# A change to a kernel

A Trainium2 kernel in raw Bass. Each change is traced through the code before it is run; then its result is given, and at the end why.

## The inputs

From the reference program:

~~~python
D_MODEL = 1024
BATCH = 1
SEQ = 512
DEPTH = 2
A_HEADS = 8
HEAD_DIM = 64
A_WIDTH = A_HEADS * HEAD_DIM
IDX_HEADS = 4
IDX_DIM = 64
TOPK_MAX = 256
Q_BLOCK = 128
ATTN_SCALE = HEAD_DIM ** -0.5
IDX_SCALE = (IDX_DIM ** -0.5) * (IDX_HEADS ** -0.5)
ROPE_THETA = 500000.0
ROT_DIM = HEAD_DIM // 4
B_HEADS = 4
B_DK = 32
B_DV = 64
B_KWIDTH = B_HEADS * B_DK
B_VWIDTH = B_HEADS * B_DV
GATE_RANK = 16
GATE_TAU = 16.0
CHUNK = 64
POOL_WINDOWS = (2, 4, 8, 16)
C_GROUPS = 4
C_GROUP_DIM = 64
C_WIDTH = C_GROUPS * C_GROUP_DIM
MIX_WIDTH = A_WIDTH + B_VWIDTH + C_WIDTH
SPLIT_SIZES = (
    A_WIDTH, A_WIDTH, A_WIDTH,
    IDX_HEADS * IDX_DIM, IDX_DIM, IDX_HEADS,
    B_KWIDTH, B_KWIDTH, B_VWIDTH, B_VWIDTH,
    GATE_RANK,
    C_WIDTH,
)
IN_WIDTH = sum(SPLIT_SIZES)
D_FF = 2816
CONV_WIDTH = 3
EPS = 1e-6
DEPTH_2 = 4
GRID_W = 64
CTX_LEN = 256
N_MIXERS = 3
MIX_WIDTH_2 = D_MODEL
A_HEADS_2 = 16
A_KV_HEADS = 4
A_GROUP = A_HEADS_2 // A_KV_HEADS
WIN_H = 8
WIN_W = 16
def setup_inputs(seed=0):
    out = dict(first_inputs(seed))
    for name, value in second_inputs(seed + 1).items():
        if name != "x":
            out[name + "_2"] = value
    return out
def setup_inputs(seed=0):
    import zlib
    import numpy as np
    out = dict(_drawn_inputs(seed))
    spreads = {}
    factors = {'b_gate': 8.0,
     'gla_norm_g': 5.83,
     'conv_b': 6.623,
     'final_norm_g': 2.865,
     'norm_g_2': 8.0,
     'ada_b_2': 7.922,
     'a_q_g_2': 8.0,
     'a_k_g_2': 8.0,
     'b_q_g_2': 8.0,
     'b_k_g_2': 8.0,
     'b_rpb_2': 8.0,
     'c_q_g_2': 8.0,
     'c_k_g_2': 8.0,
     'c_lam_q1_2': 64.0,
     'c_lam_k1_2': 64.0,
     'c_lam_q2_2': 7.657,
     'c_lam_k2_2': 8.0,
     'c_subln_g_2': 8.0}
    for name, (base, spread) in spreads.items():
        noise = np.random.default_rng([zlib.crc32(name.encode()), seed]).standard_normal(out[name].shape)
        drawn = base * np.exp(spread * noise) if base else spread * noise
        out[name] = __import__('jax').numpy.asarray(drawn.astype(out[name].dtype))
    for name, factor in factors.items():
        out[name] = (out[name] * factor).astype(out[name].dtype)
    return out
~~~

## The kernel

This version passes the check below. Parts that the changes do not touch are left out, as marked.

~~~python
from contextlib import ExitStack, contextmanager
import numpy as np
import concourse.bass as bass
from concourse import mybir
ALU = mybir.AluOpType
ACT = mybir.ActivationFunctionType
AX_X = mybir.AxisListType.X
F32 = mybir.dt.float32
F32R = mybir.dt.float32r
I32 = mybir.dt.int32
ds = bass.ds
P = 128
D = 1024
KD = D // P
S = 512
CTX = 256
N = S + CTX
# ... lines 18 to 50 left out
C_ID, C_ONE, C_ALL = 0, P, 2 * P
# ... lines 52 to 63 left out
GRID, ROWS = 64, S // 64
R_ADA, R_G, R_QG, R_KG, R_SUB, R_ALL = np.cumsum([0, 24, 8, 1, 1, 1]).tolist()
R_ALL = whole(R_ALL)
class Turns:
    def __init__(self, nc):
        free = sorted(nc.free_semaphores)
        self.halves = free[:len(free) // 2], free[len(free) // 2:]
        self.count = 0
    def next(self):
        self.count += 1
        return self.halves[self.count % 2]
# ... lines 75 to 82 left out
def sbuf(nc, mem, name, shape, dtype=F32):
    return mem.enter_context(nc.sbuf_tensor(f"{name}_{nc.next_id()}", shape, dtype))
class Chain:
    def __init__(self, engine, sem):
        self.engine, self.sem, self.n = engine, sem, 0
# ... lines 88 to 106 left out
def split_high(nc, act, M, WS, pos, j, loaded, high, multiplied, per_slot):
# ... lines 108 to 110 left out
    nc.scalar.copy(WS[j % 2][:, 0, :], M.W[:, (pos + j) % RING, :]).then_inc(high, 1)
def split_low(nc, pool, M, WS, pos, count, high, split, after=lambda j: None):
# ... lines 113 to 118 left out
def head_high(nc, M, slot):
    return nc.scalar.copy(M.head[:, 0, :], M.W[:, slot % RING, :])
def head_low(nc, M, slot):
    return nc.gpsimd.tensor_tensor(M.head[:, 1, :], M.W[:, slot % RING, :], M.head[:, 0, :], ALU.subtract)
def split_product(pe, out, a, b, start, stop):
    for n, (i, j) in enumerate(((0, 0), (0, 1), (1, 0))):
        last = pe.matmul(out, a(i), b(j), start=start and n == 0, stop=stop and n == 2)
    return last
def keep_running(pe, M, n, bank):
    for _ in range(n):
        pe.matmul(M.ps[:, bank, 256:512], M.const[:, C_ID:C_ID + P], M.const[:, 0:2 * P], start=True, stop=True)
def segments(n):
    return [(c, min(c + 512, n)) for c in range(0, n, 512)]
class SquareSum:
# ... lines 133 to 135 left out
        self.nc, self.M, self.n, self.sq, self.added = nc, M, n, sq, added
# ... lines 137 to 153 left out
    def square_last(self, act):
        act.wait_ge(self.squares_added, KD - 2)
        for i, (a, b) in enumerate(self.parts):
# ... lines 157 to 169 left out
    def sum_parts_and_spread(self, pe):
# ... lines 171 to 177 left out
        for i, c in enumerate(range(0, self.n, 2 * P)):
            pe.wait_ge(self.laid, i + 1)
            pe.matmul(root_columns(self.M, self.n)[:, c:c + 2 * P], self.M.const[:, C_ONE:C_ONE + P],
                      self.sq[:, 0, c:c + 2 * P], start=True, stop=True)
    def lay_roots(self, dve):
        summed, rooted, inverted = self.ends
        dve.wait_ge(inverted, 1)
        for m in range(0, self.n // P, 2):
            self.nc.vector.tensor_tensor(self.sq[:, 0, m * P:(m + 2) * P].rearrange("p (m j) -> p m j", j=P),
                                         self.M.const[:, C_ID:C_ID + P].unsqueeze(1).broadcast_to([P, 2, P]),
# ... lines 188 to 218 left out
        v, M, pars = self.nc.vector, self.M, self.pars
# ... lines 220 to 271 left out
        M = self.M
# ... lines 273 to 289 left out
        M, s = self.M, self.nc.scalar
# ... lines 291 to 302 left out
def column_sums(pe, M, squares, bank, start, stop):
    for m in range(squares.shape[1] // P):
        last = pe.matmul(M.ps[:, bank + m, 0:1], squares[:, m * P:(m + 1) * P], M.const[:, C_ONE:C_ONE + 1],
# ... lines 306 to 313 left out
def spread_part(pe, M, n, rstd, m):
    pe.matmul(root_columns(M, n)[:, m * P:(m + 1) * P], rstd[:, m:m + 1].broadcast_to([P, P]),
              M.const[:, C_ID:C_ID + P], start=True, stop=True)
# ... lines 317 to 321 left out
        self.nc, self.M, self.const2, self.dram, self.ones_at = nc, M, const2, const2_dram, ones_at
# ... lines 323 to 337 left out
        M = self.M
# ... lines 339 to 341 left out
class NormedInput:
    SEMS = "scaled", "input_high", "low_even", "low_odd", "part_high", "part_low"
    def __init__(self, nc, M, n, gains, shifts, h, sems, by_parts=False):
        self.nc, self.M, self.n, self.gains, self.shifts, self.h = nc, M, n, gains, shifts, h
# ... lines 346 to 357 left out
    def first_high(self, act):
        for i, ((a, b), shift) in enumerate(zip(segments(self.n), self.shifts)):
# ... lines 360 to 362 left out
    def first_low(self, dve):
        for i, ((a, b), shift) in enumerate(zip(segments(self.n), self.shifts)):
# ... lines 365 to 378 left out
    def make_high(self, act, k):
# ... lines 380 to 385 left out
        else:
            last = s.copy(self.M.hs[:, 0, k, :self.n], h)
# ... lines 388 to 411 left out
def start(nc, M, stream, x, const, const1, final_g, cond, positions, params):
# ... lines 413 to 417 left out
    with ExitStack() as mem:
# ... lines 419 to 421 left out
        with stage(nc, M.turns, "head_split", "pos_loaded", "rate_loaded", "cond_loaded", "identity_loaded", "rest_loaded",
# ... lines 423 to 429 left out
            def _(sp):
# ... lines 431 to 435 left out
                sp.dma_start(M.const[:], const).then_inc(identity_loaded, 16)
# ... lines 437 to 439 left out
                for dst, src in rest:
                    sp.dma_start(dst, src).then_inc(rest_loaded, 16)
                sp.wait_ge(rest_loaded, 16 * len(rest))
            @block.tensor
            def _(pe):
# ... lines 445 to 455 left out
                for i, k in enumerate(range(KD // 2, KD, 2)):
# ... lines 457 to 510 left out
def in_projection(nc, M, stream, first, pos, h):
# ... lines 512 to 515 left out
    with ExitStack() as mem:
# ... lines 517 to 525 left out
        with stage(nc, M.turns, *LOADED, "high", "split", "multiplied", "evicted", "gates_copied", "act_copied", "cos_part",
                   "sin_part", "lead_cos", "turned", "logits_done", "relu_done", "relu_used", "wi_scaled", "scored",
# ... lines 528 to 532 left out
            high, split, multiplied, evicted, gates_copied, act_copied, cos_part, sin_part, lead_cos, turned = sems[:10]
# ... lines 534 to 541 left out
            def _(sp):
                def exchange_halves(n):
                    sp.wait_ge(evicted, n + 1)
                    if n >= SWAPS:
                        sp.wait_ge(turned, n - SWAPS + 1)
# ... lines 547 to 581 left out
            def _(pe):
# ... lines 583 to 589 left out
                def logits(m):
                    for u, (um, hd) in enumerate(units):
# ... lines 592 to 595 left out
                        r = slice(64 * (hd % 2), 64 * (hd % 2) + 64)
# ... lines 597 to 609 left out
                for n, t in enumerate(LATER_TILES):
# ... lines 611 to 618 left out
                    if n == 0:
                        pe.wait_ge(turned, 3)
# ... lines 621 to 631 left out
                for m in range(QT):
                    last = pe.transpose(M.ps[:, 3, m * P:(m + 1) * P], kd[:, m * P:(m + 1) * P],
                                        M.const[:, C_ID:C_ID + P])
                last.then_inc(kd_turned, 1)
            @block.scalar
            def _(act):
                def relus(m):
                    for u, (um, hd) in enumerate(units):
# ... lines 640 to 651 left out
                for j in range(S_IN):
# ... lines 653 to 658 left out
                    if j == wide_at - 1:
                        for i, t in enumerate(LEAD_TILES):
                            nc.scalar.copy(M.prj[:, t, :], M.ps[:, i, :]).then_inc(evicted, 1)
                    if j == tiles_at - 1:
                        for m in range(QT):
                            nc.scalar.copy(M.vtok[:, m, V_B:V_ALL], M.ps[:, 4 + m, 0:V_ALL - V_B]
# ... lines 665 to 686 left out
                for m in range(2):
                    nc.scalar.copy(M.vtok[:, m, 0:512], M.ps[:, 4 + m, :]).then_inc(act_copied, 1)
                act.wait_ge(kd_turned, 1)
                nc.scalar.copy(M.kd_tok[:].rearrange("p m n -> p (m n)"), M.ps[:, 3, :])
            @block.vector
            def _(dve):
                def turn(n):
# ... lines 694 to 702 left out
                    nc.vector.tensor_tensor(x, x, part, ALU.add).then_inc(turned, 1)
# ... lines 704 to 710 left out
                for u, (m, hd) in enumerate(units):
# ... lines 712 to 778 left out
def linear_stage(nc, M, stream, first, pos, n, consume, scratch=None, source=None, KC=KD,
                 out=None, next_par=None):
    slots = KD * KC // KD
    with nc.sbuf_tensor(f"WS_{nc.next_id()}", [P, 2, SLOT], F32R) as odd, stage(
# ... lines 783 to 790 left out
        banks = len(segments(n))
        ring = 8 // banks
# ... lines 793 to 808 left out
        def _(act):
            tiles_squared = 0
            for j in range(slots + 1):
# ... lines 812 to 819 left out
                if j == 0 and source is not None:
                    for k in range(KC):
                        nc.scalar.copy(M.hs[:, 0, k, 0:n], source[:, k, 0:n]).then_inc(source_high, 1)
# ... lines 823 to 832 left out
        def _(pe):
            keep_running(pe, M, 3 if source is not None else 0, 0)
            for t in range(KD):
                if t >= ring:
                    pe.wait_ge(tile_taken, t - ring + 1)
                in_order = [(k, s) for k in range(KC) for s in enumerate(segments(n))]
                for k, (i, (a, b)) in in_order if t == 0 else sorted(in_order, key=lambda ks: ks[1][0]):
# ... lines 840 to 844 left out
                    last = split_product(pe, M.ps[:, banks * (t % ring) + i, 0:b - a],
# ... lines 846 to 856 left out
        def _(dve):
# ... lines 858 to 862 left out
            for t in range(KD):
                b = banks * (t % ring)
                psum = M.ps[:, b:b + banks, :].rearrange("p b n -> p (b n)")
# ... lines 866 to 876 left out
class Modulation:
    SEMS = (*LOADED, "row_done", "row_copied", "columns_done")
    def __init__(self, nc, M, row, index, stream, first, pos, sems, banks, columns):
        self.nc, self.M, self.index, self.stream, self.first, self.pos = nc, M, index, stream, first, pos
        self.loaded, (self.row_done, self.row_copied, self.columns_done) = sems[:RING], sems[RING:]
        self.banks, self.columns = banks, columns
# ... lines 883 to 886 left out
    def products(self, pe, slots):
        for j in slots:
# ... lines 889 to 892 left out
            banks = len(self.banks)
            if j % 4 == 0 and g >= banks:
                pe.wait_ge(self.row_copied, g - banks + 1)
            for i in range(2):
                strip = P // 4 * (2 * (j % 2) + i)
                pe.matmul(self.M.ps[strip:strip + P // 4, self.banks[g % banks], :], self.M.cond[:, 2 * j % KD + i, :],
                          self.M.W[:, (self.pos + j) % RING, i * 512:(i + 1) * 512],
                          start=j % 4 < 2, stop=j % 4 >= 2).then_inc(self.row_done, 1)
    def copy_rows(self, act, groups):
        for g in groups:
            act.wait_ge(self.row_done, KD * (g + 1))
            self.nc.scalar.copy(self.row[:, g * 512:(g + 1) * 512], self.M.ps[:, self.banks[g % len(self.banks)], :]
                                ).then_inc(self.row_copied, 1)
    def turn(self, pe, groups=range(3 * KD // 4)):
        for g in groups:
            pe.wait_ge(self.row_copied, g + 1)
            for t in range(4 * g, 4 * g + 4):
                last = pe.matmul(self.columns[:, 2 * t:2 * t + 2], self.row[:, t * P:(t + 1) * P],
                                 self.M.const1[:, F_PICK:F_PICK + 2], start=True, stop=True)
            last.then_inc(self.columns_done, 1)
    def store(self, dve):
        dve.wait_ge(self.columns_done, 3 * KD // 4)
        self.nc.vector.tensor_copy(self.M.mods[:, ds(self.index, 1)].rearrange("p o t i -> p (o t i)"), self.columns)
def pooled_tokens(nc, M, pool, u, v, w, pool_step):
# ... lines 917 to 921 left out
    def double(dst, src, i, shift):
        step(g.tensor_tensor(dst[:, i, pad:], src[:, i, pad:], src[:, i, pad - shift:pad - shift + S], ALU.add))
# ... lines 924 to 939 left out
        self.nc, self.M = nc, M
# ... lines 941 to 978 left out
        self.nc, self.M, self.far = nc, M, far
# ... lines 980 to 1028 left out
class RowOperands:
    def __init__(self, nc, M, mem, n_queries, n_keys, q_tile, q_scale, k_tile, band=None):
# ... lines 1031 to 1035 left out
        self.keys = lambda t, cols: M.prj[:, k_tile(t), slice(*cols)]
        self.queries = lambda t, cols: M.prj[:, q_tile + t, slice(*cols)]
        self.q_part = lambda s, i, cols: self.qq[s][:, i, self.front + cols[0]:self.front + cols[1]]
        self.k_part = lambda s, i, cols: self.kk[s][:, i, slice(*cols)]
# ... lines 1040 to 1057 left out
    def k_high(self, s, t, cols):
        return self.nc.scalar.copy(self.k_part(s, 0, cols), self.keys(t, cols))
# ... lines 1060 to 1074 left out
    def scores(self, pe, out, s, s_keys, q0, keys):
        half = lambda hd: slice(64 * hd, 64 * hd + 64)
        for kc, sc, c in keys:
            for n, (i, j) in enumerate(((0, 0), (1, 0), (0, 1))):
                for hd in range(2):
                    last = pe.matmul(out(hd)[:, sc:sc + c], self.qq[s][half(hd), i, q0:q0 + P],
# ... lines 1081 to 1116 left out
        for hd in range(2):
            self.o.add_window(0, hd).then_inc(self.windowed, 1)
class Works:
    def __init__(self, groups, shared_keys=None):
        self.groups = groups
        self.works = [(g, p, *tile) for g, (p, _, _, tiles) in enumerate(groups) for tile in tiles]
# ... lines 1123 to 1126 left out
        for g, (p, *_) in enumerate(groups):
# ... lines 1128 to 1141 left out
    def columns(self, x):
        return [sc + i * P for _, sc, c in self.works[x][3] for i in range(c // P)]
    def tail(self, x):
        return max(0, self.size(x) // P - 4)
# ... lines 1146 to 1159 left out
def difference_attention(nc, M, W, operands, v_col, out, gate, minus):
# ... lines 1161 to 1164 left out
    raw = lambda g: M.prj[:, groups[g][0], slice(*groups[g][1])]
    with ExitStack() as mem:
        prob, probT = sbuf(nc, mem, "prob", [P, 2 * ring, n_keys]), sbuf(nc, mem, "probT", [P, 2, n_keys // P, P])
# ... lines 1168 to 1173 left out
        parts = lambda x: [W.columns(x)[i:i + 4] for i in range(0, W.size(x) // P, 4)]
# ... lines 1175 to 1177 left out
        unit = lambda x, hd: prob[:, (2 * x + hd) % (2 * ring), W.first(x):W.first(x) + W.size(x)]
        def banks(x, hd):
# ... lines 1180 to 1182 left out
        scores = lambda x, hd: banks(x, hd)[:, first(x):first(x) + W.size(x)]
        with stage(nc, M.turns, "scored", "maxed", "exped", "inverted", "weight_known", "combined", "turned",
                   "front_copied", "back_copied", "weighted", "raw_copied", "clamp_done", "squared", "reduced",
                   "queries_high", "queries_low", "keys_high", "keys_low") as (block, sems):
            (scored, maxed, exped, inverted, weight_known, combined, turned, front_copied, back_copied, weighted,
# ... lines 1188 to 1211 left out
            def _(pe):
                def turn(y, i):
# ... lines 1214 to 1217 left out
                    for j, sc in enumerate(parts(y)[i]):
                        last = pe.transpose(M.ps[:, 6, j * P:j * P + P], prob[:, (2 * y + 1) % (2 * ring), sc:sc + P],
                                            M.const[:, C_ID:C_ID + P])
                    last.then_inc(turned, 1)
                for x in range(X + 3):
                    if x < X:
# ... lines 1224 to 1229 left out
                        operands.scores(pe, lambda hd: banks(x, hd), g % 2, g % 2, m * P // 2,
# ... lines 1231 to 1236 left out
                    if x >= 3:
# ... lines 1238 to 1243 left out
                        for j, kb in enumerate(W.blocks(y)):
                            last = pe.matmul(summed, probT[:, y % 2, j, :], M.vtok[:, kb, v_col(p):v_col(p) + P],
# ... lines 1246 to 1250 left out
            def _(act):
                for x in range(X + 6):
                    if 2 <= x < X + 2:
                        y = x - 2
                        act.wait_ge(turned, turns(y) + 1)
                        if y >= 2:
                            act.wait_ge(weighted, y - 1)
                        nc.scalar.copy(probT[:, y % 2, 0:len(parts(y)[0]), :], turned_parts(y, 0)
                                       ).then_inc(front_copied, 1)
                    if x < X:
                        for hd in range(2):
                            u = 2 * x + hd
                            act.wait_ge(maxed, u + 1)
                            if x >= ring:
                                act.wait_ge(turned, turns(x - ring + 1))
# ... lines 1266 to 1290 left out
            def _(dve):
# ... lines 1292 to 1295 left out
                for x in range(X + 8):
# ... lines 1297 to 1314 left out
                    if 2 <= x < X + 2 and not W.small(x - 2):
                        y = x - 2
                        dve.wait_ge(turned, turns(y + 1))
                        nc.vector.tensor_copy(probT[:, y % 2, 4:, :], turned_parts(y, 1)).then_inc(back_copied, 1)
                    for lag, dst in ((5, near), (6, far)):
                        if x - lag in ends:
                            g = ends.index(x - lag)
                            dve.wait_ge(squared, 2 * g + 2)
                            src = clamped[:, g % 2] if lag == 5 else scaled
                            nc.vector.tensor_reduce(dst[:, W.start[g]:ends[g]],
                                                    src[:, 0:width(g)].rearrange("p (t n) -> p t n", n=P), AX_X,
                                                    ALU.add).then_inc(reduced, 1)
        pairs = max(p for p, *_ in groups) + 1
        order = {(p, m): x for x, (_, p, m, *_) in enumerate(works)}
        per_pair = len(order) // pairs
        widths = per_pair * P
        with stage(nc, M.turns, "vector_step", "mean_done", "rooted", "factor_done", "act_scaled", "dve_scaled", "out_turned",
# ... lines 1332 to 1346 left out
            def _(pe):
                for p in range(pairs):
# ... lines 1349 to 1352 left out
                    for t in range(per_pair):
                        last = pe.transpose(M.ps[:, 2 * (p % 4) + t // 4, t % 4 * P:t % 4 * P + P],
                                            M.prj[:, p, t * P:(t + 1) * P], M.const[:, C_ID:C_ID + P])
# ... lines 1356 to 1387 left out
        return ((0, S - P // 2, P // 2), (P // 2, 0, P // 2))
    return ((0, m * P // 2, P),)
def attention_by_keys(nc, M, W, operands, v_col, out, gate=None, bias=None, side=None):
    X, works, groups = W.X, W.works, W.groups
    act_copies = lambda n: sum(1 if W.small(x) else 2 for x in range(n))
    dve_copies = lambda n: sum(W.small(x) or W.tail(x) > 0 for x in range(n))
    banded = sum(works[W.start[g]][4] is not None for g in range(len(groups))) if operands.band else 0
    pool_queries = operands.scale == 1.0
    q_at = lambda m: 0 if m == "edges" else operands.front + m * P // 2
    summed_at = lambda hd: M.ps[64 * hd:64 * hd + 64, 7, 0:P]
    inverse_at = lambda hd: M.ps[64 * hd:64 * hd + 64, 7, P:2 * P]
    n_keys = max(W.first(x) + W.size(x) for x in range(X))
# ... lines 1400 to 1407 stand in the diff
            if side:
                side.use(sems[18:])
            (scored, maxed, exped, inverted, turned, turn_copied, dve_turn_copied, weighted, gate_applied, gated,
             queries_high, queries_low, keys_high, keys_low, *band_loaded, windowed,
             fronts_copied) = sems[:18]
            if operands.band:
                @block.sync
                def _(sp):
                    for g in range(1, banded):
                        if g >= 2:
                            sp.wait_ge(maxed, 2 * W.start[g - 1])
                        operands.band_load(sp, g % 2, groups[g][0]).then_inc(band_loaded[g % 2], 16)
                    for i, loaded in enumerate(band_loaded):
# ... lines 1421 to 1446 left out
            def _(pe):
                for x in range(X + 2):
# ... lines 1449 to 1453 left out
                                pe.wait_ge(fronts_copied, g)
                            if W.loads[g]:
                                pe.wait_ge(keys_low, W.key_loads(g))
                        if x:
                            pe.wait_ge(exped, max(1, W.exps_ahead(x)))
                        operands.scores(pe, lambda hd: W.scores(M, x, hd), g % 2, W.key_slot[g], q_at(m), keys
                                        ).then_inc(scored, 1)
                        if x < 2 and not side:
                            keep_running(pe, M, 4, 7)
                    if side:
                        side.mix(pe, x)
                    if 1 <= x <= X:
                        y = x - 1
                        for hd in range(2):
                            pe.wait_ge(exped, 2 * y + hd + 1)
                            if y:
                                pe.wait_ge(turn_copied, act_copies(y - 1) + 1 if hd == 0 else act_copies(y))
# ... lines 1471 to 1478 stand in the diff
                        p, nb = works[y][1], len(W.blocks(y))
                        pe.wait_ge(turn_copied, act_copies(y + 1))
                        if dve_copies(y + 1):
                            pe.wait_ge(dve_turn_copied, dve_copies(y + 1))
                        if y:
                            pe.wait_ge(gated, y)
                        if side:
                            side.turned_columns(pe, x)
                        for j, kb in enumerate(W.blocks(y)):
                            for hd in range(2):
                                pe.matmul(summed_at(hd), M.vtok[:, kb, v_col(p) + 64 * hd:v_col(p) + 64 * hd + 64],
                                          probT[:, (2 * y + hd) % 4, j, :], start=j == 0, stop=j == nb - 1)
                        pe.wait_ge(inverted, y + 1)
                        for hd in range(2):
                            last = pe.matmul(inverse_at(hd),
                                             inv[:, 2 * y + hd:2 * y + hd + 1].broadcast_to([P, 64]),
                                             M.const[:, C_ID:C_ID + P], start=True, stop=True)
                        last.then_inc(weighted, 1)
                    if side:
                        side.products(pe, x)
            @block.scalar
            def _(act):
                def exponential(x, hd):
                    u, n, c0 = 2 * x + hd, W.size(x), W.first(x)
                    act.wait_ge(maxed, u + 1)
                    if u >= 4:
                        act.wait_ge(turned, u - 3)
                    nc.scalar.activation(prob[:, u % 4, c0:c0 + n], W.scores(M, x, hd)[:, c0:c0 + n], ACT.Exp,
                                         bias=low[:, u:u + 1], scale=-1.0 if works[x][4] else 1.0,
                                         accum_out=total[:, u:u + 1]).then_inc(exped, 1)
                def copy_turned(y, hd):
                    u, n = 2 * y + hd, min(4, W.size(y) // P)
# ... lines 1511 to 1518 stand in the diff
                    if x < X:
                        exponential(x, 0)
                        if x and W.double(x):
                            copy_turned(x - 1, 0)
                        exponential(x, 1)
                    if x:
                        if x == X or not W.double(x):
                            copy_turned(x - 1, 0)
                        if not W.small(x - 1):
                            copy_turned(x - 1, 1)
                    if x < X and works[x][0] + 1 < len(groups):
                        g, n = works[x][0], x - W.start[works[x][0]]
# ... lines 1531 to 1539 left out
            def _(dve):
# ... lines 1541 to 1543 left out
                for x in range(X + 3):
                    if 1 <= x < X and not W.double(x):
                        invert(x - 1)
                    if x >= 3:
                        p, m = works[x - 3][1:3]
                        dve.wait_ge(weighted, x - 2)
                        for c, t, n in pieces(m):
                            dst, summed = out[:, p, t:t + n], M.ps[:, 7, c:c + n]
                            if gate is None:
                                ins = nc.vector.tensor_copy(dst, summed)
                            else:
                                ins = nc.vector.tensor_tensor(dst, summed, M.prj[:, gate[0] + p, t:t + n], ALU.mult)
# ... lines 1556 to 1570 left out
                                dve.wait_ge(windowed, 2 * g)
                            s = W.scores(M, x, hd)[:, c0:c0 + n]
                            nc.vector.tensor_tensor_reduce(s, s, bias(g % 2, m, hd), -1.0, -LOWEST, ALU.add, ALU.min,
                                                           low[:, u:u + 1]).then_inc(maxed, 1)
                        else:
                            nc.vector.tensor_reduce(low[:, u:u + 1], W.scores(M, x, hd)[:, c0:c0 + n], AX_X, ALU.max,
                                                    negate=True).then_inc(maxed, 1)
                    if 1 <= x <= X and (x == X or W.double(x)):
                        invert(x - 1)
                    if 1 <= x <= X and (W.tail(x - 1) or W.small(x - 1)):
                        y = x - 1
                        dve.wait_ge(turned, 2 * y + 2)
                        if y >= 2:
# ... lines 1584 to 1595 stand in the diff
                        operands.q_low(g % 2, groups[g][0], groups[g][1]).then_inc(queries_low, 1)
                if side:
                    side.store(dve)
def gated_linear_attention(nc, M, far, index, stream, first, pos):
    par, const1, ident = M.par, M.const1, M.const[:, C_ID:C_ID + P]
    q, k, decay, eb, kd_tok = M.prj[:, T_QB, :], M.prj[:, T_KB, :], M.decay, M.eb, M.kd_tok
    gates = M.prj[:, T_RB:T_RB + 2, :]
    half = lambda h: slice(64 * (h % 2), 64 * (h % 2) + 64)
    strip = lambda h: slice(B_DK * h, B_DK * (h + 1))
    wedges = ((0, R // 2, R // 2), (R // 2, R, R))
    with ExitStack() as mem:
        sb = lambda name, shape: sbuf(nc, mem, name, shape)
        pair = sb("pair", [P, BLOCKS, R, NSUB, R])
        sums, after, fade = sb("sums", [P, S]), sb("after", [P, B_DV, NSUB]), sb("fade", [P, B_DV, NSUB])
# ... lines 1610 to 1614 left out
        with stage(nc, M.turns, "added", "gained_copied", "faded", "scanned", "cleared", "diff", "clamped", "exped", "times_k", "times_q",
# ... lines 1616 to 1626 left out
            def _(pe):
                slots = lambda a, b: modulation.products(pe, range(a, b))
                columns = lambda a, b: modulation.turn(pe, range(a, b))
# ... lines 1630 to 1660 left out
                for c in range(NSUB):
                    tokens = slice(SUB * (c % 4), SUB * (c % 4) + SUB)
# ... lines 1663 to 1670 left out
                columns(0, 1)
# ... lines 1672 to 1678 left out
                columns(1, 2)
# ... lines 1680 to 1688 left out
                columns(2, 3)
# ... lines 1690 to 1698 left out
                columns(3, 4)
# ... lines 1700 to 1707 left out
                columns(4, 5)
# ... lines 1709 to 1717 left out
                columns(5, 6)
# ... lines 1719 to 1732 left out
            def _(act):
                rows = lambda g: modulation.copy_rows(act, range(g, g + 1))
                def near(a):
                    for w, (i0, i1, n) in enumerate(wedges):
# ... lines 1737 to 1739 left out
                    for w, (i0, i1, n) in enumerate(wedges):
# ... lines 1741 to 1744 left out
                rows(0)
# ... lines 1746 to 1748 left out
                nc.scalar.copy(fade[:, :, 1:NSUB], eb[:, 2 * SUB - 1::SUB].unsqueeze(1).broadcast_to([P, B_DV, NSUB - 1])
                               ).then_inc(faded, 1)
                act.wait_ge(added, 1)
                nc.scalar.copy(gained[:].rearrange("p v (b c) -> p v b c", c=4),
                               M.ps[:, 0:4, 0:4 * B_DV].rearrange("p c (b v) -> p v b c", v=B_DV)
                               ).then_inc(gained_copied, 1)
                rows(1)
                act.wait_ge(summed, BLOCKS)
                nc.scalar.copy(sums[:], M.ps[:, 4, :]).then_inc(sums_copied, 1)
                nc.scalar.activation(rstd[:, 0:1], M.eps[:, 0:1], ACT.Sqrt)
                rows(2)
                rows(3)
                rows(4)
                act.wait_ge(out_done, 1)
                for h in (1, 3):
                    nc.scalar.copy(heads[half(h), h // 2, :], M.ps[half(h), h, :]).then_inc(act_copied, 1)
# ... lines 1765 to 1771 left out
                rows(5)
# ... lines 1773 to 1775 left out
            def _(dve):
                v = nc.vector
                rows_of = lambda src, a, i0, i1: subs(src)[:, :, a * R + i0:a * R + i1].rearrange("p c r -> p r c")
                i_side = lambda src, a, i0, i1, n: rows_of(src, a, i0, i1).unsqueeze(3).broadcast_to(
                    [P, i1 - i0, NSUB, n])
                j_side = lambda src, a, i0, i1, n: subs(src)[:, :, a * R:a * R + n].unsqueeze(1).broadcast_to(
# ... lines 1782 to 1788 left out
                for a in range(BLOCKS):
                    for w, (i0, i1, n) in enumerate(wedges):
# ... lines 1791 to 1795 left out
                    for w, (i0, i1, n) in enumerate(wedges):
# ... lines 1797 to 1825 left out
def feed_forward(nc, M, stream, first, pos, gains, glu, consume, next_par, passage=None):
    par = M.par
    with ExitStack() as mem:
# ... lines 1829 to 1833 left out
        with stage(nc, M.turns, *LOADED, "high", "split", "multiplied", "a_copied", "tap", "silu_done", "b_taken",
# ... lines 1835 to 1896 left out
            def _(act):
# ... lines 1898 to 1902 left out
                for f in range(FC + 2):
                    if f < FC:
# ... lines 1905 to 1909 left out
                        nc.scalar.copy(a[:, f % 2, 2:], M.ps[:, (2 * f) % 8, :]).then_inc(a_copied, 1)
# ... lines 1911 to 1917 left out
                    if f >= 2:
                        act.wait_ge(b_taken, f - 1)
                        nc.scalar.copy(glu[:, 0, f - 2, :], g[:, f % 2, :]).then_inc(glu_high, 1)
# ... lines 1921 to 1978 left out
def add_turned(M):
    rows = lambda ap: ap.rearrange("p (r c) -> p r c", c=GRID)
    def consume(v, t, psum):
        return v.tensor_tensor(M.x2[:, t, 0:S].rearrange("p (c r) -> p r c", r=ROWS), rows(M.xT[:, t, 0:S]),
                               rows(psum[:, 0:S]), ALU.add)
    return consume
def first_block(nc, M, stream, params, passage):
    causal = lambda m: ((0, 0, (m + 1) * P),)
    for layer in range(DEPTH):
        base = layer * S_LAYER
        with ExitStack():
            half_stream = lambda name, chunks: nc.sbuf_tensor(f"{name}_{nc.next_id()}", [P, 2, chunks, S], F32R)
            with ExitStack() as mix:
# ... lines 1992 to 2001 left out
                tail = ExitStack()
                tail.enter_context(masked)
                far = FarFactors(nc, M, tail)
# ... lines 2005 to 2015 left out
                tail.close()
# ... lines 2017 to 2034 left out
def values_projection(nc, M, stream, first, pos, gains, shifts, h, residual=None):
# ... lines 2036 to 2099 left out
def tiles_projection(nc, M, stream, first, pos, widths, q_tiles, z_tile, rope, const2, modulate_next, rows_ahead=None,
# ... lines 2101 to 2104 left out
    rows = M.prj[:, z_tile + 7, :]
    batches = [range(t, min(t + 4, z_tile)) for t in range(0, z_tile, 4)]
    pairs = [(t, t + 1) for t in range(0, z_tile, 2)]
    quarter = lambda t: slice(P // 4 * (t % 4), P // 4 * (t % 4) + P // 4)
# ... lines 2109 to 2111 left out
    with ExitStack() as mem, stage(
            nc, M.turns, *LOADED, "high", "split", "multiplied", "evicted", "squared", "summed", "rooted", "inverted", "spread",
            "normed", "gate_copied", "even_swapped", "odd_swapped", "cos_part", "sin_part", "turned",
# ... lines 2115 to 2121 left out
        swapped, (cos_part, sin_part, turned, modulated) = sems[11:13], sems[13:17]
# ... lines 2123 to 2128 left out
        bank = lambda t: 2 * (t % 2)
        flat = lambda b, n: M.ps[:, b:b + 2, :].rearrange("p b n -> p (b n)")[:, 0:n]
        @block.sync
        def _(sp):
            def exchange_halves(t):
                sp.wait_ge(evicted, t + 1)
                if t >= 2:
                    sp.wait_ge(turned, t - 1)
# ... lines 2137 to 2148 left out
        def _(pool):
            def turn_cos(j):
# ... lines 2151 to 2155 left out
                if j == z_tile + 3:
                    pool.wait_ge(inverted, 1)
                    nc.gpsimd.tensor_copy(row_parts[:, 0, 0:S], rows[:, 0:S]).then_inc(front_high, 1)
                    pool.wait_ge(front_high, 1)
                    nc.gpsimd.tensor_tensor(row_parts[:, 1, 0:S], rows[:, 0:S], row_parts[:, 0, 0:S], ALU.subtract
# ... lines 2161 to 2165 left out
        def _(pe):
            def sum_rows(b):
                pe.wait_ge(squared, batches[b][-1] + 1)
                for i, (x, y) in enumerate(segments(N)):
# ... lines 2170 to 2176 left out
            def spread_rows(i):
# ... lines 2178 to 2181 left out
                for s, (x, y) in enumerate(segments(N)):
                    for part in range(2):
                        for n, t in enumerate(pairs[i]):
# ... lines 2185 to 2188 left out
            for t in range(tiles):
# ... lines 2190 to 2195 left out
                for i, (a, b) in enumerate(segments(widths[t])):
                    for k in range(KD):
                        last = split_product(pe, M.ps[:, bank(t) + i, 0:b - a],
# ... lines 2199 to 2204 left out
                for b, batch in enumerate(batches):
# ... lines 2206 to 2210 left out
        def _(act):
            for t in range(tiles):
# ... lines 2213 to 2219 left out
                if j == 2:
                    act.wait_ge(summed, len(batches))
                    for (a, b), used in zip(segments(N), (P, P if widths[0] == N else 2 * (z_tile - q_tiles) * 16)):
                        nc.scalar.activation(rows[0:used, a:b], M.ps[0:used, 4 + a // 512, 0:b - a], ACT.Sqrt,
                                             bias=M.eps[0:used, 0:1], scale=1.0 / HEAD).then_inc(rooted, 1)
                act.wait_ge(multiplied, KD * (t + 1))
                if t < z_tile:
                    nc.scalar.activation(M.prj[:, t, 0:n], flat(bank(t), n), ACT.Copy, scale=gain(t)
# ... lines 2228 to 2230 left out
                    nc.scalar.activation(squares[:, t % 6, 0:n], flat(bank(t), n), ACT.Square).then_inc(squared, 1)
                    continue
                if j < 2 and rope and shared:
                    act.wait_ge(turned, z_tile)
                if j == 7:
                    act.wait_ge(spread, len(pairs))
                nc.scalar.activation(M.prj[:, t, 0:n], flat(bank(t), n), ACT.Copy if j < 2 else ACT.Silu
# ... lines 2238 to 2243 left out
        def _(dve):
# ... lines 2245 to 2249 left out
            for t in range(z_tile if rope else 0):
# ... lines 2251 to 2255 left out
                nc.vector.tensor_tensor(x, x, part, ALU.add).then_inc(turned, 1)
            dve.wait_ge(rooted, 2)
            for a, b in segments(N):
                used = P if a == 0 or widths[0] == N else 2 * (z_tile - q_tiles) * 16
                nc.vector.reciprocal(rows[0:used, a:b], rows[0:used, a:b]).then_inc(inverted, 1)
            dve.wait_ge(inverted, 2)
            nc.vector.tensor_copy(row_parts[0:used, 0, S:N], rows[0:used, S:N]).then_inc(back_high, 1)
            dve.wait_ge(back_high, 1)
            nc.vector.tensor_tensor(row_parts[0:used, 1, S:N], rows[0:used, S:N], row_parts[0:used, 0, S:N], ALU.subtract
                                    ).then_inc(rows_split, 1)
            if rope:
                dve.wait_ge(turned, z_tile)
            for i, pair in enumerate(pairs):
                dve.wait_ge(spread, i + 1)
                for n, t in enumerate(pair):
# ... lines 2271 to 2275 left out
        self.nc, self.M, self.lams, self.lambda_init, self.par = nc, M, lams, lambda_init, par
# ... lines 2277 to 2287 left out
        v, M = self.nc.vector, self.M
# ... lines 2289 to 2296 left out
def first_rows(nc, M, rows):
    band = rows.band
    with stage(nc, M.turns, *FirstRows.SEMS) as (block, sems):
        rows.use(sems)
        if band:
            @block.sync
            def _(sp):
                rows.load(sp)
# ... lines 2305 to 2308 left out
        def _(pool):
            rows.key_low(pool)
            if band:
                rows.copy_fronts(pool)
                rows.add_windows(pool)
        @block.scalar
        def _(act):
            rows.highs(act)
        @block.vector
        def _(dve):
            if band:
                rows.clear()
            rows.query_low(dve)
def second_block(nc, M, stream, first, pars, const2_dram, bias_dram, lams, out):
# ... lines 2323 to 2325 left out
    with ExitStack() as two:
        sb = lambda name, shape: sbuf(nc, two, name, shape)
        const2 = M.const2 = sb("const2", [P, X_WIN])
        M.spreads = sbuf(nc, two, "spreads", [P, 4, P], F32R)
        for i, kind in enumerate(KINDS):
# ... lines 2331 to 2336 left out
            with ExitStack() as mix:
# ... lines 2338 to 2349 left out
                if ahead:
                    operands = new_operands()
                    rows = FirstRows(operands, (0, S), (0, N))
                with ExitStack() as project:
# ... lines 2354 to 2360 left out
                    tiles_projection(nc, M, stream, at, at % RING, [n_out] * PAIRS2 + [N] * k_tiles + [n_out] * KD,
                                     PAIRS2, z_tile, kind != 1, const2,
                                     lambda step: i + 1 < LAYERS and modulate(nc, M, pars, i + 1, step),
                                     rows if ahead else None, weight, residual)
# ... lines 2365 to 2399 left out
def program(nc, x, positions, stream, params, const, const1, final_g, cond, ctx, params2, const2, bias_band,
            lams, out):
    with ExitStack() as mem:
        sb = lambda *spec: sbuf(nc, mem, *spec)
        M = Memory()
        M.turns = Turns(nc)
        x_all = sb("xT", [P, KD + 1, N])
        M.xT, M.x2 = x_all[:, 1:KD + 1, :], x_all[:, 0:KD, :]
        M.W = sb("W", [P, RING, SLOT])
        M.head = sb("head", [P, 2, SLOT], F32R)
        M.const = sb("const", [P, C_ALL])
        small = sb("small", [P, 2 * WHOLE])
        M.eps, M.fg, M.rstd = small[:, 0:1], small[:, 1:1 + KD], small[:, 1 + KD:1 + KD + NT]
        M.minus, M.sub_gain = small[:, 16:17], small[:, 17:18]
        M.gain, M.shift = (small[:, i:i + 2 * KD].rearrange("p (x k) -> p x k", k=KD) for i in (32, 48))
        M.fg_square, M.last_pair, M.x_rstd, M.eps_square = small[:, 64:72], small[:, 72:74], small[:, 74:78], small[:, 78:79]
        M.pairs = small[:, 80:83]
        M.mods = sb("mods", [P, LAYERS, 3 * KD, 2])
        pars = sb("par2", [P, LAYERS, R_ALL])
        M.ps = mem.enter_context(nc.psum_tensor("ps", [P, 8, 512], F32))
        with ExitStack() as one:
# ... lines 2421 to 2424 left out
            start(nc, M, stream, x, const, const1, final_g, cond, positions, params)
            first_block(nc, M, stream, params, (ctx, params2, pars))
        M.xT = M.x2
# ... lines 2428 to 2431 left out
def constants():
    c, f, x = (np.zeros((P, n), np.float32) for n in (C_ALL, F_ALL, X_ALL))
    i = np.arange(P)
    c[i, C_ID + i] = 1
# ... lines 2436 to 2491 left out
def columns(v):
    return v.reshape(-1, P).T
# ... lines 2494 to 2504 left out
def second_stream(w_ins, w_outs):
    parts = []
    for i, kind in enumerate(KINDS):
# ... lines 2508 to 2516 left out
def second_params(ada_b, norm_g, q_gs, k_gs, sub_g):
    par = np.zeros((LAYERS, P, R_ALL), np.float32)
    for i, kind in enumerate(KINDS):
        par[i, :, R_ADA:R_ADA + 24] = columns(ada_b[i])
        par[i, :, R_G:R_G + KD] = columns(norm_g[i])
# ... lines 2522 to 2536 left out
def first_params(norm1_g, norm2_g, b_gate, gla_norm_g, pool_scale, conv_w, conv_b, w_gate_up, w_pool):
    par = np.zeros((DEPTH + 1, P, Q_ALL), np.float32)
    for l in range(DEPTH):
        par[l, :, Q_G1:Q_G1 + KD] = columns(norm1_g[l])
        par[l, :, Q_G2:Q_G2 + KD] = columns(norm2_g[l])
        par[l, :, Q_BG] = b_gate[l]
        par[l, :, Q_GLG:Q_GLG + 2] = columns(gla_norm_g[l].reshape(-1))
        par[l, :, Q_PS:Q_PS + 2] = columns(pool_scale[l])
        par[l, :, Q_CW:Q_CW + 3 * FC] = conv_w[l].reshape(3, FC, P).transpose(2, 1, 0).reshape(P, -1)
        par[l, :, Q_CB:Q_CB + FC] = columns(conv_b[l])
        par[l, 0:16, Q_WGU:Q_WGU + P] = w_gate_up[l]
        for g in range(4):
            r = slice(64 * (g % 2), 64 * (g % 2) + 64)
            par[l, r, Q_POOL + P * (g // 2) + r.start:Q_POOL + P * (g // 2) + r.stop] = w_pool[l, g]
    return par
def kernel(**inputs):
# ... lines 2553 to 2555 left out
    const, const1, const2 = constants()
    rows = lambda v: np.ascontiguousarray(v.T.reshape(KD, P, -1).transpose(1, 0, 2))
    arrays = {
        "x": rows(a["x"][0]),
# ... lines 2560 to 2566 left out
        "const": const,
        "const1": const1,
        "final_g": np.ascontiguousarray(columns(a["final_norm_g"])),
        "cond": rows(padded(np.stack([a["c_2"][0], a["c_ctx_2"]], 1), P // 4).T),
        "ctx": rows(a["ctx_2"][0]),
# ... lines 2572 to 2586 left out
~~~

## The check

Each version is built for the chip and then run in the instruction-level simulator with its race detector on. The run must end, and the outputs must be finite and agree with the reference within bounds. A version can fail by a data race, a semaphore race, a deadlock, NaN or inf, wrong values, a read of memory that it has not written, or a refusal by the build. The simulator fills memory that was never written with NaN and refuses most reads of bytes that still belong to an earlier tile.

## Change 1, to the kernel above

~~~diff
--- before.py
+++ after.py
@@ -1400,8 +1400,16 @@
     with ExitStack() as mem:
         prob, probT = sbuf(nc, mem, "prob", [P, 4, n_keys]), sbuf(nc, mem, "probT", [P, 4, n_keys // P, P])
         low, total, inv = (sbuf(nc, mem, name, [P, 2 * X]) for name in ("low", "total", "inv"))
-        turn_at = lambda x, hd, j: (M.ps[:, 4 + 2 * hd, j * P:j * P + P] if j < 4 else
-                                    M.ps[:, 5, (hd * W.tail(x) + j - 4) * P:(hd * W.tail(x) + j - 3) * P])
+        halves = lambda r: slice(64 * r, 64 * r + 64)
+        def turn_at(x, hd, j, r):
+            bank, c = (4 + 2 * r, 256 * hd + 64 * j) if j < 4 else (5 + 2 * r, 256 * r + 64 * (hd * W.tail(x) + j - 4))
+            return M.ps[:, bank, c:c + 64]
+        def turned_blocks(hd, n):
+            banks = M.ps[:, 4:7, :].rearrange("p b (x n) -> p b x n", n=64)[:, 0:3:2, 4 * hd:4 * hd + n, :]
+            return banks.rearrange("p b x n -> p x b n")
+        def turned_tail(n):
+            return [M.ps[:, 5 + 2 * r, 256 * r:256 * r + 2 * n * 64].rearrange("p (h x n) -> p h x n", h=2, n=64)
+                    for r in range(2)]
         with stage(nc, M.turns, "scored", "maxed", "exped", "inverted", "turned", "turn_copied",
                    "dve_turn_copied", "weighted", "gate_applied", "gated", "queries_high", "queries_low", "keys_high",
                    "keys_low", "band0_loaded", "band1_loaded", "windowed", "fronts_copied", *(side.SEMS if side else ())) as (block, sems):
@@ -1471,8 +1479,9 @@
                                 if dve_copies(y) and (hd or W.tail(y)):
                                     pe.wait_ge(dve_turn_copied, dve_copies(y))
                             for j, sc in enumerate(W.columns(y)):
-                                last = pe.transpose(turn_at(y, hd, j), prob[:, (2 * y + hd) % 4, sc:sc + P],
-                                                    M.const[:, C_ID:C_ID + P])
+                                for r in range(2):
+                                    last = pe.transpose(turn_at(y, hd, j, r), prob[halves(r), (2 * y + hd) % 4, sc:sc + P],
+                                                        M.const[halves(r), C_ID + 64 * r:C_ID + 64 * r + 64])
                             last.then_inc(turned, 1)
                     if x >= 2:
                         y = x - 2
@@ -1511,8 +1520,8 @@
                     act.wait_ge(turned, u + 1)
                     if y >= 2:
                         act.wait_ge(weighted, y - 1)
-                    nc.scalar.copy(probT[:, u % 4, 0:n, :], M.ps[:, 4 + 2 * hd, 0:n * P].rearrange(
-                        "p (x n) -> p x n", n=P)).then_inc(turn_copied, 1)
+                    nc.scalar.copy(probT[:, u % 4, 0:n, :].rearrange("p x (b n) -> p x b n", b=2), turned_blocks(hd, n)
+                                   ).then_inc(turn_copied, 1)
                 for x in range(X + 1):
                     if side:
                         side.copy_rows(act, x)
@@ -1584,12 +1593,13 @@
                             dve.wait_ge(weighted, y - 1)
                         if W.small(y):
                             n = W.size(y) // P
-                            dst, src = probT[:, (2 * y + 1) % 4, 0:n, :], M.ps[:, 6, 0:n * P]
-                            src = src.rearrange("p (x n) -> p x n", n=P)
+                            nc.vector.tensor_copy(probT[:, (2 * y + 1) % 4, 0:n, :].rearrange("p x (b n) -> p x b n", b=2),
+                                                  turned_blocks(1, n)).then_inc(dve_turn_copied, 1)
                         else:
-                            dst, src = probT[:, 2 * y % 4:2 * y % 4 + 2, 4:4 + W.tail(y), :], M.ps[:, 5, 0:2 * W.tail(y) * P]
-                            src = src.rearrange("p (h x n) -> p h x n", h=2, n=P)
-                        nc.vector.tensor_copy(dst, src).then_inc(dve_turn_copied, 1)
+                            for r, src in enumerate(turned_tail(W.tail(y))):
+                                last = nc.vector.tensor_copy(
+                                    probT[:, 2 * y % 4:2 * y % 4 + 2, 4:4 + W.tail(y), 64 * r:64 * r + 64], src)
+                            last.then_inc(dve_turn_copied, 1)
                     if x < X and works[x][0] + 1 < len(groups) and not pool_queries and x - W.start[works[x][0]] == 2:
                         g = works[x][0] + 1
                         dve.wait_ge(queries_high, g)
~~~

### Trace

1. The diff, hunk by hunk.
- Hunk 1: `turn_at` gains a half index `r`. Blocks j < 4 go to bank 4 + 2r, columns 256·hd + 64j, 64 wide. Tail blocks j ≥ 4 go to bank 5 + 2r, columns 256r + 64(hd·tail + j − 4). New views are `turned_blocks` (banks 4 and 6) and `turned_tail` (banks 5 and 7).
- Hunk 2: each PE transpose becomes two, on `prob` partitions 0-63 and 64-127, with a 64×64 identity block. `turned` is still incremented once per (y, hd).
- Hunk 3: the ScalarE copy in `copy_turned` reads `turned_blocks(hd, n)`. `turn_copied` is unchanged.
- Hunk 4: the VectorE small-case copy reads `turned_blocks(1, n)`. The tail copy becomes two copies, with `dve_turn_copied` on the last.

2. Operands of the new transposes. Are the shapes and partitions legal?
- The input `prob[halves(r), ., sc:sc + P]` is [64, 128] and the output `M.ps[:, bank, c:c + 64]` is [128, 64].
- `c[i, C_ID + i] = 1`, so for r = 1 rows 64-127 and columns 64-127 form a 64×64 identity, starting at the same partition as the data.
- The two halves are different row tiles. They write banks 4 and 6, or 5 and 7, so one pair never shares a bank.
- All operands are fp32. The shapes fit.

3. Layout of the views. Do the values land where `probT` expects them?
- `turned_blocks(hd, n)` cuts banks into 64-column chunks and takes banks 4 and 6 (`0:3:2`), chunks 4·hd to 4·hd + n.
- For hd = 1, j = 2 the writer's column is 256 + 128 = 384, which is chunk 6 = 4 + 2. These agree.
- The destination `p x (b n)` puts r = 0 in query columns 0-63 and r = 1 in 64-127, the original order.
- Tail with tail = 2 (768 keys): r = 1 writes bank 7 columns 256, 320, 384, 448, ending at 512. `turned_tail` reads 256:512 as (h, x, n). These agree.
- `summed_at` and `inverse_at` use bank 7 columns 0:128 and 128:256, so the bytes are disjoint from the tail's.
- On values alone the change is consistent.

4. Banks 4 and 6 now hold both heads. Before the change head 0 owned bank 4 and head 1 owned bank 6. Is the head-0 copy kept apart from the head-1 transposes?
- The first trip with transposes is x = 1, y = 0. PE runs `pe.wait_ge(exped, 1)`, transposes hd 0, and `turned` becomes 1.
- PE then runs `pe.wait_ge(exped, 2)`. Every other wait sits under `if y:` and is skipped. The hd 1 transposes write banks 4 and 6, columns 256 upward, all 128 partitions.
- ScalarE `copy_turned(0, 0)` waits only on `act.wait_ge(turned, u + 1)`, which is `turned` ≥ 1. It then reads banks 4 and 6, columns 0 to 64n, all partitions.
- In ScalarE program order, x = 0 issues `exponential(0, 0)` and `exponential(0, 1)`. The head-0 copy comes at x = 1, after `exponential(1, 0)`, or after both exponentials when `W.double` is false.
- `exped` ≥ 2 therefore comes from instructions ahead of the copy and does not put the PE writes after it.
- The copy never waits for `turned` ≥ 2, so it is not put after the writes either.
- `maxed` ≥ 3 depends on `scored` for x = 1, which PE increments before these transposes, so it gives no order.
- Nothing orders the pair.

5. The same pair on later trips.
- Middle trip, y = 2, not small: the hd 1 transposes wait for `exped` ≥ 6 and `turn_copied` ≥ act_copies(2), which covers ScalarE's copies of y = 0 and 1. `copy_turned(2, 0)` is the next increment.
- Ahead of that copy ScalarE runs `exponential(3, 0)` with u = 6, waiting for `turned` ≥ 3. That is below the 6 that marks the hd 1 transposes of y = 2.
- When `W.double` is false, `exponential(3, 1)` waits for `turned` ≥ 4, still below 6.
- Last trip, x = X: no exponential runs, and `copy_turned(X − 1, 0)` waits for `turned` ≥ 2X − 1 while the hd 1 transposes give 2X.
- The pair is unordered on every y.
- The Trainium skill, page "PSUM — Partial Sum Buffer", states that two engines on one bank and quadrant at once collide even on disjoint columns, and that guarding must go by bank. This is a PSUM bank conflict.

6. The hd 0 transposes of y against the head-1 copy of y − 1.
- The wait for hd 0 is `act_copies(y - 1) + 1`, the head-0 copy of y − 1 only. For y = 1 that is `turn_copied` ≥ 1.
- `copy_turned(0, 1)` is increment 2 and now reads banks 4 and 6, which the hd 0 transposes of y = 1 write.
- Between them PE waits for `exped` ≥ 3. `exponential(1, 0)` precedes `copy_turned(0, 1)` on ScalarE, so this gives no order.
- In the small case VectorE does that copy. The PE wait `dve_copies(y) and (hd or W.tail(y))` is skipped for hd 0 with tail 0.
- This is a second unordered same-bank pair, one trip later.

7. Bank 7 with a tail.
- PE writes tail halves of y = x − 1 into bank 7, while VectorE at `x >= 3` reads `M.ps[:, 7, c:c + n]` after `weighted`.
- PE's wait on `gated` comes only after the transposes of that trip.
- With a tail and y ≥ 1, PE waits for `dve_turn_copied` ≥ dve_copies(y), the tail copy of y − 1 at VectorE trip y. The `summed` read for y − 2 is at VectorE trip y + 1, later, so it is not covered.
- The tail copy of y against the `summed_at` matmuls for y − 1 is likewise unordered: VectorE waits for `weighted` ≥ y − 1 only, and those matmuls give `weighted` = y.
- These conflicts need more than 512 keys. The first block's `causal` reaches (m + 1)·128 ≤ 512, so they come later.
- The bodies of `side` and `W.scores`, and their banks, are left out.

8. Semaphores.
- Counts of `turned`, `turn_copied` and `dve_turn_copied` per trip are unchanged, and no wait is removed, so no deadlock follows.
- The PSUM page states that matmuls start and complete in program order, so `last.then_inc(turned, 1)` covers both halves.
- `dve_turn_copied` sits on the second tail copy only. The skill states a strict FIFO queue for VectorE, which is issue order. This is a smaller doubt, reached only with a tail.
- Every column read by the new views is written by a transpose of the same y before the matching `turned` value, so no unwritten read arises.

9. Weighing. Values, shapes and counts hold. The fault met first is the one in step 4: at y = 0 of the first `attention_by_keys` call, the ScalarE read and the hd 1 PE writes share banks 4 and 6 with no semaphore between them, on every schedule. Steps 6 and 7 follow later. The Trainium skill does not say whether the race detector tracks PSUM by bank or by byte, and all the conflicts found are on disjoint bytes, which leaves some chance of a pass. The forecast is a data race reported as a PSUM bank conflict.

Verdict before the run: it fails with a data race (chance of passing: 10 in 100).

### Result

The version failed with a data race.

~~~text
PsumBankConflict: PSUM bank conflict (core 0): Activation READ(ps) and the earlier PE WRITE(ps) both use PSUM bank 4, partitions 0-31, and nothing orders them: the earlier instruction is PE instruction #705 and engine Activation is only synchronized with PE instructions through #704.
Prior Instruction I-1905 :  PE Matmult wait:S[exped_1773]>=2 out=[dt.float32@ps_set+2304:[[4096, 128], [1, 64]]] in=[dt.float32@const_52_set:[[256, 64], [1, 64]], dt.float32@prob_1768_set+512:[[2048, 64], [1, 128]]] start_tensor_calc=True stop_tensor_calc=True is_transpose=True tile_size=(64, 128) tile_position=(0, 0) 
Current Instruction I-2532 : ACT TensorCopy wait:S[turned_1773]>=1 out=[dt.float32@probT_1769_set:[[2048, 128], [1, 128]]] in=[dt.float32@ps_set+2048:[[4096, 128], [1024, 2], [1, 64]]]  update:S[turn_copied_1773]++1
~~~

## Trying a fix

Step 4 names it: PE #705 waits `exped` >= 2 and writes offset 2304, bank 4 column 256; Activation waits `turned` >= 1 and reads offset 2048. Ordering by bank is needed here, for steps 5 to 7, and between the small-case ScalarE and VectorE reads.

~~~diff
--- before.py
+++ after.py
@@ -1476,7 +1476,9 @@
                             pe.wait_ge(exped, 2 * y + hd + 1)
                             if y:
-                                pe.wait_ge(turn_copied, act_copies(y - 1) + 1 if hd == 0 else act_copies(y))
-                                if dve_copies(y) and (hd or W.tail(y)):
+                                pe.wait_ge(turn_copied, act_copies(y))
+                                if dve_copies(y):
                                     pe.wait_ge(dve_turn_copied, dve_copies(y))
+                            if y >= 2 and W.tail(y):
+                                pe.wait_ge(gated, y - 1)
                             for j, sc in enumerate(W.columns(y)):
                                 for r in range(2):
@@ -1518,5 +1520,5 @@
                 def copy_turned(y, hd):
                     u, n = 2 * y + hd, min(4, W.size(y) // P)
-                    act.wait_ge(turned, u + 1)
+                    act.wait_ge(turned, 2 * y + 2)
                     if y >= 2:
                         act.wait_ge(weighted, y - 1)
@@ -1590,8 +1592,10 @@
                         y = x - 1
                         dve.wait_ge(turned, 2 * y + 2)
-                        if y >= 2:
-                            dve.wait_ge(weighted, y - 1)
+                        done = y if W.tail(y) else y - 1
+                        if done > 0:
+                            dve.wait_ge(weighted, done)
                         if W.small(y):
                             n = W.size(y) // P
+                            dve.wait_ge(turn_copied, act_copies(y + 1))
                             nc.vector.tensor_copy(probT[:, (2 * y + 1) % 4, 0:n, :].rearrange("p x (b n) -> p x b n", b=2),
                                                   turned_blocks(1, n)).then_inc(dve_turn_copied, 1)
~~~

Copies now start after both heads' transposes, and the next transposes follow all copies. Small VectorE copies follow ScalarE's. Bank 7 tails wait for `gated`, and their copies for the preceding `weighted` matmuls. Each new wait points to an earlier trip or earlier work of the same trip, so no cycle appears in the printed order. Left-out `side` and gating code, and tail transposes sharing bank 7 with full-height matmuls, remain the risk. Chance of passing: 77 in 100.

The patched version passed the check.

The patched version passed the check and was not run on a chip. The pass shows the reported pair ordered, so the patch cures the fault. It keeps the half-height transposes and gives up the overlap of the head-0 copy with the hd 1 transposes. The reported pair is ordered by the wait of `copy_turned` for `turned` >= `2 * y + 2`. No run tested any of the other changed waits alone, so their need is argued from the code. The `gated` wait rests on the left-out lines that raise `gated`.

## Why change 1 failed

The rule comes from the message and from the Trainium skill, page "PSUM — Partial Sum Buffer": two engines on one bank and quadrant at the same time collide even on disjoint columns. Before the change the ScalarE wait `turned` >= `u + 1` sufficed, because head 0 owned bank 4 and head 1 owned bank 6. On a chip (not run), an overlap in time would raise `PSUM_COLLISION` and could corrupt the read.

The trace in hindsight. Steps 4 and 5 decided it and hold: step 4 named the reported pair, and step 5 supplied the bank rule.

The result settles the doubt of step 9: the detector reports PSUM conflicts by bank and partitions, even on disjoint bytes. The failing run stopped at the first conflict, so those of steps 6 and 7 and the doubt of step 8 were not shown by it. The patched version orders the pairs of steps 6 and 7 as well.

The trace did not list the small case in which ScalarE copies head 0 and VectorE copies head 1 out of the same two banks. The skill counts reads against reads as collisions too, and the patch puts the VectorE copy second.

Some steps rested on left-out lines: step 4 on the wait behind `maxed`, steps 5 and 6 on `W.small` and `W.double`, step 7 on the first call being the causal one.

To carry over. When a change moves two PE outputs that had separate PSUM banks into shared banks, recheck every wait of the copies that read them and of the next writes. Each reader must be ordered against all other engines' accesses to that bank and quadrant, not only against the writes to its own columns.
